# A change to a kernel

A Trainium2 kernel in raw Bass. Each change is traced through the code before it is run; then its result is given, and at the end why.

## The inputs

From the reference program:

~~~python
D_MODEL = 1024
BATCH = 1
SEQ = 512
DEPTH = 1
GRID_W = 64
N_HEADS = 8
HEAD_DIM = 64
ATTN_WIDTH = N_HEADS * HEAD_DIM
CONV_WIDTH = D_MODEL // 2
CONV_K = 3
WIN_ROWS_MAX = 8
WIN_COLS = 16
Q_COL_BLOCK = 16
KEY_COL_SPAN = 32
D_FF = 4 * D_MODEL
EPS = 1e-6
NEG_INF = -1e30
PROJ_SPLITS = [ATTN_WIDTH, ATTN_WIDTH, ATTN_WIDTH, CONV_WIDTH, CONV_WIDTH, CONV_WIDTH, D_MODEL]
PROJ_WIDTH = 3 * ATTN_WIDTH + 3 * CONV_WIDTH + 2 * D_MODEL
DEPTH_2 = 2
N_A_LAYERS = DEPTH_2 // 2
N_B_LAYERS = DEPTH_2 - N_A_LAYERS
D_FF_2 = 2816
RMS_EPS = 1e-6
RWKV_HEAD = 64
RWKV_HEADS = D_MODEL // RWKV_HEAD
DECAY_LORA = 64
AAA_LORA = 64
GATE_LORA = 128
GN_EPS = 64e-5
ATT_HEAD = 64
Q_HEADS = D_MODEL // ATT_HEAD
KV_HEADS = 4
GROUP = Q_HEADS // KV_HEADS
WINDOW = 128
BLOCK = 128
KV_WIDTH = KV_HEADS * ATT_HEAD
MASK_VALUE = -1e30
_drawn_inputs = setup_inputs
def setup_inputs(seed=0):
    out = dict(first_inputs(seed))
    for name, value in second_inputs(seed + 1).items():
        if name != "x":
            out[name + "_2"] = value
    return out
def setup_inputs(seed=0):
    import zlib
    import numpy as np
    out = dict(_drawn_inputs(seed))
    spreads = {}
    factors = {'q_norm_g': 8.0,
     'k_norm_g': 8.0,
     'rwkv_w1_2': 8.0,
     'rwkv_w2_2': 8.0,
     'rwkv_gn_b_2': 3.492,
     'attn_b_q_2': 8.0}
    for name, (base, spread) in spreads.items():
        noise = np.random.default_rng([zlib.crc32(name.encode()), seed]).standard_normal(out[name].shape)
        drawn = base * np.exp(spread * noise) if base else spread * noise
        out[name] = __import__('jax').numpy.asarray(drawn.astype(out[name].dtype))
    for name, factor in factors.items():
        out[name] = (out[name] * factor).astype(out[name].dtype)
    return out
~~~

## The kernel

This version passes the check below. Parts that the changes do not touch are left out, as marked.

~~~python
from contextlib import ExitStack
import numpy as np
from concourse import mybir
from concourse.alu_op_type import AluOpType as ALU
F32 = mybir.dt.float32
F32R = mybir.dt.float32r
ACT = mybir.ActivationFunctionType
AX_X = mybir.AxisListType.X
P = 128
T = 512
D = 1024
NT = D // P
SLAB = 2048
EPS = 1e-6
GN_EPS = 64e-5
DECAY = float(np.exp(-0.5))
CH = 64
NCH = T // CH
# ... lines 19 to 25 stand in the diff
    out = []
    for c, n in enumerate(FFN_CHUNKS):
        out += [(f"ffn{f}_in{c}", n), (f"ffn{f}_out{c}", 4)]
    return out
_PARTS += _ffn_parts(0) + [("lora", 2), ("r", 4), ("k", 4), ("v", 4), ("rwkv_o", 4)] + _ffn_parts(1)
_PARTS += [("kv", 2)] + _ffn_parts(2) + [("q2", 4), ("o2", 4)] + _ffn_parts(3)
FIRST = {}
_n = 0
for _name, _k in _PARTS:
    FIRST[_name] = _n
# ... lines 36 to 45 left out
NVEC = _v
# ... lines 47 to 98 left out
def build(nc, x_in, stream, vec_in, cst_in, spread_in, restart_in, bias_in, mask_in, swa_in,
          x_out):
    ctx = ExitStack()
    with ctx:
# ... lines 103 to 106 left out
        w_raw = sb("w_raw", [P, 2, SLAB])
# ... lines 108 to 110 left out
        ybuf = sb("ybuf", [P, NT, T + 2])
        work = sb("work", [P, 24, T])
        scratch = sb("scratch", [P, 4, T])
        vecs = sb("vecs", [P, NVEC])
# ... lines 115 to 119 left out
        area = sb("area", [P, 32, T])
        base = nc.sbuf_base - 32 * T * 4
        act_hi = nc.alloc_sbuf_tensor_at("act_hi", [P, NT, T], F32R, offset=base)
        act_lo = nc.alloc_sbuf_tensor_at("act_lo", [P, NT, T], F32R, offset=base + 8 * T * 4)
        hid_hi = nc.alloc_sbuf_tensor_at("hid_hi", [P, NT, T], F32R, offset=base + 16 * T * 4)
        hid_lo = nc.alloc_sbuf_tensor_at("hid_lo", [P, NT, T], F32R, offset=base + 24 * T * 4)
        ps = ctx.enter_context(nc.psum_tensor("ps", [P, 8, 512], F32))
# ... lines 127 to 133 stand in the diff
            "gate_made", "hid_made", "tile_made",
            "qk_sq", "qk_sum", "qk_mean", "qk_root", "qk_recip", "qk_bcast", "qk_done",
            "at_s", "at_vblk", "at_vt", "at_max", "at_exp", "at_vtok", "at_p", "at_pt", "at_ptsb", "at_o", "at_osb",
            "branch_made", "merged_made", "conv_done", "out_stored",
            "t_made", "mix_made", "mix_hi", "mix_lo", "lora_mm", "lora_lo", "lora_out", "spilled",
            "duo_loaded", "v_loaded", "lora_g_out", "duo_vec", "kk_sq", "kk_sum", "kk_max", "kk_root", "kk_recip", "act_prep",
# ... lines 140 to 143 left out
            "pe_waited", "spread_loaded", "dve_free", "merged_hi",
        )}
        raw_loaded = (S["raw0_loaded"], S["raw1_loaded"])
        banks_free = (S["banks0_free"], S["banks1_free"])
        def c(name, a=0, n=None, p0=0, p1=P):
            n = n if n is not None else {"ident": 128, "ones": 128, "blk64": 128, "blk1": 128, "sel": 16}.get(name, 64)
            return cst[p0:p1, CST[name] + a:CST[name] + a + n]
        def vec(name, k=0):
            return vecs[:, VEC[name] + k:VEC[name] + k + 1]
        def pairs(t):
            return t[:, :, 0:T].rearrange("p (a b) t -> p a b t", b=2)
# ... lines 155 to 162 stand in the diff
        sinks = cst[:, NCST - 16:NCST]
        p_buf = yflat[:, 1536:3072].rearrange("p (b h k) -> p b h k", b=3, h=2)
        pt_buf = yflat[:, 3072:4096].rearrange("p (b h a k) -> p b h a k", b=2, h=2, a=2)
        vb_buf = scratch[:, 2, :].rearrange("p (b k) -> p b k", b=2)
        vt_buf = scratch[:, 3, :].rearrange("p (b a k) -> p b a k", b=2, a=2)
        NORMS = ["first", "mlp"]
# ... lines 169 to 201 left out
        STEPS = (16, 32)
# ... lines 203 to 253 left out
            return [work[64 * h:64 * h + 64, 20 + t // 16, 128 * n:128 * n + 128] for n in (max(b - 1, 0), b)]
        def swa_v(t, h, part):
            b = t % 4
            n = b if part else max(b - 1, 0)
            return work[:, 16 + n // 2, 256 * (n % 2) + 128 * (t // 16) + 64 * h:256 * (n % 2) + 128 * (t // 16) + 64 * h + 64]
# ... lines 259 to 269 stand in the diff
                for s in range(2):
                    sp.wait_ge(S["lo_made"], i * 2 + (s - 1))
                    sp.dma_start(w_raw[:, s, :], stream[i * 2 + s]).then_inc(raw_loaded[s], 16)
        @block.gpsimd
        def _(pool):
            tt = nc.gpsimd.tensor_tensor
            def lo(n, s):
                pool.wait_ge(S["hi_made"], n + 1)
                tt(w_lo[:, s, :], w_raw[:, s, :], w_hi[:, s, :].bitcast(F32), ALU.subtract).then_inc(S["lo_made"], 1)
            def split(first, end):
                with pool.Fori(0, (end - first) // 2) as i:
# ... lines 281 to 284 left out
            for name, n in POST_NO.items():
# ... lines 286 to 290 left out
                for k in range(NT):
                    pool.wait_ge(S["t_scaled"], NT * n + k + 1)
                    tt(x[:, k, :], x[:, k, :], work[:, k, :], ALU.add).then_inc(S["x_made"], 1)
        @block.tensor
        def _(pe):
            mm = nc.tensor.matmul
            def slab_start(first, i, s):
                pe.wait_ge(S["lo_made"], i * 2 + (first + s + 1))
                if first or not isinstance(i, int):
                    pe.wait_ge(banks_free[s], i + first // 2)
            def slab(first, i, s, hi, lo, kt=8, middle=None):
                slab_start(first, i, s)
                for m in range(2):
                    for k in range(kt):
                        inst = product(s, m, k, hi, lo, k == kt - 1)
                    if m == 0 and middle is not None:
                        middle()
                inst.then_inc(S["slab_mm"], 1)
# ... lines 309 to 315 left out
            def slabs(first, count, hi, lo, kt=8, begin=0):
                with pe.Fori(begin, count // 2) as i:
                    for s in range(2):
                        slab(first, i, s, hi, lo, kt=kt)
            def eager_slab(first, hi, lo, kt, wait_tile):
                slab_start(first, 0, 0)
                for k in range(kt):
                    wait_tile(k)
                    for m in range(2):
                        inst = product(0, m, k, hi, lo, k == kt - 1)
                inst.then_inc(S["slab_mm"], 1)
            def out_slabs(key, first, kt):
                eager_out(key, first, kt)
                slab(first, 0, 1, hid_hi, hid_lo, kt=kt)
                slabs(first, 4, hid_hi, hid_lo, kt=kt, begin=1)
            def eager_out(key, first, kt):
                def pair_made(k):
                    if k % 2 == 0:
                        pe.wait_ge(S["hid_made"], PAIR_STEPS[key] + k // 2 + 1)
# ... lines 335 to 340 stand in the diff
                if count > 2:
                    slabs(first, count, act_hi, act_lo, begin=1)
            def post_slabs(name, first, hi, lo, kt=8, eager=None):
                for i in range(2):
                    for s in range(2):
# ... lines 346 to 350 left out
                        else:
                            slab(first, i, s, hi, lo, kt=kt)
# ... lines 353 to 355 left out
            def wide_slab(first, s, hi, lo, k0):
                slab_start(first, 0, s)
                for m in range(4):
                    for k in range(4):
                        a = k * 512 + m * 128
                        wh, wl = w_hi[:, s, a:a + 128], w_lo[:, s, a:a + 128]
                        out = ps[:, 4 * s + m, :]
                        mm(out, wh, hi[:, k0 + k, :], start=(k == 0), stop=False)
                        mm(out, wh, lo[:, k0 + k, :], start=False, stop=False)
                        inst = mm(out, wl, hi[:, k0 + k, :], start=False, stop=(k == 3))
                inst.then_inc(S["slab_mm"], 1)
# ... lines 367 to 374 left out
            def spread_rms(name):
                pe.wait_ge(S["diag_made"], NORM[name] + 1)
                mm(ps[:, 5, :], c("ones"), scratch[:, 2, :], start=True, stop=True).then_inc(S["rstd_mm"], 1)
# ... lines 378 to 389 left out
            def attention(a, q_of, k_of, v_of):
                g0, steps = 16 * a, STEPS[a]
                for t in range(steps + 3):
                    if t < steps:
                        if t >= 2:
                            pe.wait_ge(S["at_max"], g0 + t - 1)
# ... lines 396 to 419 left out
                    if t >= 3:
                        u = t - 3
                        pe.wait_ge(S["at_ptsb"], g0 + u + 1)
                        if u:
                            pe.wait_ge(S["at_osb"], g0 + u)
# ... lines 425 to 452 left out
            def rwkv_duo(g, more):
# ... lines 454 to 501 left out
                    pe.wait_ge(S["sa_out"], g * NCH + (n + 1))
                    waited()
                    part(2, ch("bT"), of(sa_sb), False, True).then_inc(S["st_mm"], 1)
                    part(3 + n % 2, of(sa_sb), ch("RbT"), False, True).then_inc(S["y_mm"], 1)
                if more:
# ... lines 507 to 531 stand in the diff
                mm(ps[:, 5, :], c("ones"), scratch[:, 2, :], start=True, stop=True).then_inc(S["grstd_mm"], 1)
# ... lines 533 to 540 stand in the diff
                else:
                    slabs(FIRST[f"mlp_in{cn}"], 4, act_hi, act_lo)
                out_slabs(f"mlp{cn}", FIRST[f"mlp_out{cn}"], 8)
            ffn(0)
            for n in range(4):
                sums("mixer0_pre", n)
            spread_rms("mixer0_pre")
            n = FIRST["lora"]
            pe.wait_ge(S["lo_made"], n + 1)
            for j, (col, hi, lo) in enumerate(((0, act_hi, act_lo), (0, hid_hi, hid_lo), (128, act_hi, act_lo))):
# ... lines 551 to 557 left out
                inst.then_inc(S["lora_mm"] if j < 2 else S["slab_mm"], 1)
            pe.wait_ge(S["lora_lo"], 1)
            pe.wait_ge(S["lo_made"], n + 2)
            for j in range(24):
# ... lines 562 to 572 left out
                inst.then_inc(S["lora_mm"] if j < 23 else S["slab_mm"], 1)
            pe.wait_ge(S["banks1_free"], FIRST["r"] // 2)
            for name, j, hi, lo in (("r", 3, act_hi, act_lo), ("k", 4, hid_hi, hid_lo), ("v", 5, act_hi, act_lo)):
                eager_slab(FIRST[name], hi, lo, NT, lambda k: pe.wait_ge(S["mix_lo"], NT * j + k + 1))
# ... lines 577 to 582 left out
            pe.wait_ge(banks_free[0], FIRST["rwkv_o"] // 2)
            pe.wait_ge(banks_free[1], FIRST["rwkv_o"] // 2)
# ... lines 585 to 587 left out
            for m in range(NT):
# ... lines 589 to 591 left out
                mm(ps[:, 4 + m % 2, :], c("blk64"), work[:, m, :], start=True, stop=True).then_inc(S["gn_mean"], 1)
                if m:
                    pe.wait_ge(S["gn_sq"], m)
                    mm(ps[0:16, 6, :], c("sel", 16 * (m - 1)), scratch[:, (m - 1) % 2, :], start=(m == 1), stop=False).then_inc(S["gn_sum"], 1)
            pe.wait_ge(S["gn_sq"], NT)
            mm(ps[0:16, 6, :], c("sel", 16 * 7), scratch[:, 1, :], start=False, stop=True).then_inc(S["gn_sum"], 1)
            pe.wait_ge(S["gn_recip"], 1)
            for m in range(NT):
                if m >= 2:
                    pe.wait_ge(S["gn_scaled"], m - 1)
                mm(ps[:, 4 + m % 2, :], spread[0:16, 128 * m:128 * m + 128], rows16, start=True, stop=True).then_inc(S["gn_bcast"], 1)
            post_slabs("mixer0_post", FIRST["rwkv_o"], act_hi, act_lo,
                       eager=lambda: eager_slab(FIRST["rwkv_o"], act_hi, act_lo, NT, lambda k: pe.wait_ge(S["gn_lo"], k + 1)))
# ... lines 605 to 608 left out
            for s in range(2):
                pe.wait_ge(banks_free[s], FIRST["o2"] // 2)
# ... lines 611 to 621 left out
        def _(act):
            af = nc.scalar.activation
            def hi_next(first, i, s):
                act.wait_ge(raw_loaded[1 - s], (i + (first // 2 + s + 1 if s else first // 2 + 1)) * 16)
                if first + s or not isinstance(i, int):
                    act.wait_ge(S["slab_mm"], i * 2 + (first + s))
                nc.scalar.copy(w_hi[:, 1 - s, :], w_raw[:, 1 - s, :]).then_inc(S["hi_made"], 1)
            def slabs(first, count, body=None, head=None):
                def one(i, s, more=True, head=None):
                    if more:
                        hi_next(first, i, s)
                    if head is not None:
                        head()
                    if body is not None:
                        act.wait_ge(S["slab_mm"], i * 2 + (first + s + 1))
                        body(i, s)
                begin = 1 if head is not None else 0
                end = first + count == SLABS
                if begin:
                    one(0, 0, head=head)
                    one(0, 1)
                if count // 2 - end > begin:
                    with act.Fori(begin, count // 2 - end) as i:
                        one(i, 0)
                        one(i, 1)
                if end:
                    one(count // 2 - 1, 0)
                    one(count // 2 - 1, 1, more=False)
            def evacuated(end):
                for s in range(2):
                    act.wait_ge(banks_free[s], end // 2)
            def root(name):
                act.wait_ge(S["mean_made"], NORM[name] + 1)
                af(small[:, 4:8], small[:, 0:4], ACT.Sqrt).then_inc(S["root_made"], 1)
            def norm_of_x(name, x_ready=None):
                for n in range(4):
                    if x_ready is not None:
                        x_ready(2 * n + 1)
                    af(pairs(squares(name))[:, n], pairs(x)[:, n], ACT.Square).then_inc(S["sq_made"], 1)
                root(name)
            def pre(name, free, x_ready):
                act.wait_ge(S["slab_mm"], free)
                for k in range(NT):
                    x_ready(k)
                    af(act_hi[:, k, :], x[:, k, :], ACT.Copy, scale=vec(GAIN[name], k)).then_inc(S["uhi_made"], 1)
            def x_after(name):
                return lambda k: act.wait_ge(S["x_made"], NT * POST_NO[name] + k + 1)
            def x_after_slabs(first):
                return lambda k: act.wait_ge(banks_free[k // 2 % 2], first // 2 + k // 4 + 1)
# ... lines 671 to 676 left out
            def ffn(f, free, x_ready):
                pre(f"ffn{f}_pre", free, x_ready)
                for cn, n in enumerate(FFN_CHUNKS):
# ... lines 680 to 683 left out
                    begin = 0
                    if cn == 0:
# ... lines 686 to 689 left out
                        begin = 1
# ... lines 691 to 738 left out
                        nc.scalar.copy(work[:, tile, 128 * j:128 * j + 128], ps[:, 3, 0:128]).then_inc(S["at_osb"], 1)
# ... lines 740 to 753 left out
            def rwkv_act():
# ... lines 755 to 765 left out
                act.wait_ge(S["slab_mm"], n0 + 1)
                af(work[:, 2, :], ps[:, 2, :], ACT.Sigmoid).then_inc(banks_free[0], 1)
                hi_next(n0, 0, 1)
                act.wait_ge(S["lora_lo"], 1)
                for j in range(16):
                    kind, m = divmod(j, NT)
                    act.wait_ge(S["lora_mm"], j + 3)
                    af(work[:, j, :], ps[:, j % 4, :], ACT.Sigmoid, bias=vec(("w0", "a0")[kind], m)).then_inc(S["lora_out"], 1)
# ... lines 774 to 776 left out
                mix(3, lambda: act.wait_ge(S["slab_mm"], n0 + 1))
                act.wait_ge(banks_free[1], n0 // 2 + 1)
                act.dma_start(spill[G_], work[:, 16:24, :]).then_inc(S["spilled"], 16)
                def keep(tiles):
                    def body(i, s):
                        nc.scalar.copy(pairs(tiles)[:, i * 2 + s], banks(2 * s)).then_inc(banks_free[s], 1)
                    return body
                def before_r():
                    mix(4, lambda: act.wait_ge(S["slab_mm"], n0 + 2))
# ... lines 786 to 789 left out
                slabs(FIRST["k"], 4, keep(work[:, 8:16, :]), head=lambda: mix(5, lambda: act.wait_ge(S["slab_mm"], FIRST["k"])))
                evacuated(FIRST["k"] + 4)
                act.dma_start(spill[K_], work[:, 8:16, :]).then_inc(S["spilled"], 16)
                act.dma_start(spread[0:16, :], spread_in).then_inc(S["spread_loaded"], 16)
                act.dma_start(restart, restart_in).then_inc(S["spread_loaded"], 16)
                steps = prep_act(0)
                for n in range(4):
                    i, s = divmod(n, 2)
                    hi_next(FIRST["v"], i, s)
                    act.wait_ge(S["slab_mm"], FIRST["v"] + n + 1)
                    nc.scalar.copy(pairs(v_tiles)[:, n], banks(2 * s)).then_inc(banks_free[s], 1)
                    act.wait_ge(banks_free[s], FIRST["v"] // 2 + i + 1)
                    act.dma_start(pairs(spill[V_])[:, n], pairs(v_tiles)[:, n]).then_inc(S["spilled"], 16)
# ... lines 803 to 815 left out
                for m in range(NT):
# ... lines 817 to 819 left out
                    af(scratch[:, m % 2, :], work[:, m, :], ACT.Square).then_inc(S["gn_sq"], 1)
                act.wait_ge(S["gn_var"], 1)
                af(rows16b, rows16, ACT.Sqrt).then_inc(S["gn_root"], 1)
                for m in range(NT + 1):
                    if m < NT:
                        act.wait_ge(S["gn_scaled"], m + 1)
                        af(work[:, m, :], work[:, m, :], ACT.Identity, scale=vec("gn_g", m), bias=vec("gn_b", m)).then_inc(S["gn_affine"], 1)
                    if m:
                        act.wait_ge(S["gn_gated"], m)
                        nc.scalar.copy(act_hi[:, m - 1, :], work[:, m - 1, :]).then_inc(S["gn_hi"], 1)
                post_slabs("mixer0_post", FIRST["rwkv_o"])
            def load_v(g):
                act.dma_start(IN_V, pairs(spill[V_])[:, g]).then_inc(S["v_loaded"], 16)
            def prep_act(g):
                def load():
                    act.wait_ge(S["dve_free"], g + 1)
                    for tile, row in ((IN_LW, LW_), (IN_K, K_), (IN_A, A_), (IN_R, R_)):
                        act.dma_start(tile, pairs(spill[row])[:, g]).then_inc(S["duo_loaded"], 16)
                def kk():
                    act.wait_ge(S["duo_vec"], g + 1)
                    act.wait_ge(S["duo_loaded"], g * 64 + 64)
                    for q in range(2):
                        af(scratch[:, q, :], IN_K[:, q, :], ACT.Square, scale=duo_vec[:, q:q + 1]).then_inc(S["kk_sq"], 1)
# ... lines 843 to 848 left out
                def kk_norm():
                    act.wait_ge(S["kk_max"], g + 1)
                    af(rows16, rows16, ACT.Sqrt).then_inc(S["kk_root"], 1)
# ... lines 852 to 861 left out
            def duo_act(g, more):
# ... lines 863 to 867 left out
                act.dma_start(pairs(spill[BON_])[:, g], bonus_sb).then_inc(S["spilled"], 16)
# ... lines 869 to 872 left out
                for n in range(NCH):
                    act.wait_ge(S["sa_mm"], g * NCH + (n + 1))
                    af(sa_sb, ps[:, 1, 0:128], ACT.Copy, scale=-1.0).then_inc(S["sa_out"], 1)
                    if n in steps:
                        steps[n]()
                    act.wait_ge(S["y_mm"], g * NCH + (n + 1))
                    nc.scalar.copy(y_to[:, :, 64 * n:64 * n + 64], ps[:, 3 + n % 2, 0:128].rearrange("p (q t) -> p q t", q=2)).then_inc(S["y_out"], 1)
                if more:
                    act.wait_ge(S["y_out"], (g + 1) * NCH)
# ... lines 882 to 920 stand in the diff
            ffn(0, FIRST["mlp_out3"], x_after_slabs(FIRST["mlp_out3"]))
            rwkv_act()
            ffn(1, FIRST["ffn1_in0"], x_after("mixer0_post"))
            pre("kv", FIRST["kv"], x_after("ffn1_post"))
            slabs(FIRST["kv"], 2, head=lambda: norm_of_x("kv"))
            ffn(2, FIRST["ffn2_in0"], lambda k: None)
            pre("mixer1_pre", FIRST["q2"], x_after("ffn2_post"))
            def q2_head():
                norm_of_x("mixer1_pre")
                act.dma_start(work[:, 18, :].rearrange("p (b k) -> p b k", b=2), swa_in).then_inc(S["swa_loaded"], 16)
            slabs(FIRST["q2"], 4, head=q2_head)
            act.wait_ge(S["vtok_mm"], 1)
            nc.scalar.copy(work[:, 16:18, :], ps[:, 4:6, :]).then_inc(S["vtok_out"], 1)
            attention(1, None)
            for k in range(NT):
                act.wait_ge(S["at_osb"], STEPS[0] + STEPS[1])
                nc.scalar.copy(act_hi[:, k, :], work[:, k, :]).then_inc(S["merged_hi"], 1)
# ... lines 938 to 943 left out
        def _(dve):
            tt = nc.vector.tensor_tensor
            stt = nc.vector.scalar_tensor_tensor
            ts = nc.vector.tensor_scalar
            copy = nc.vector.tensor_copy
            def norm(name, factor=1.0):
                r = NORM[name]
                dve.wait_ge(S["sum_mm"], 4 * (r + 1))
                ts(small[:, 0:4], ps[:, 4, 0:4], EPS, None, ALU.add).then_inc(S["mean_made"], 1)
                dve.wait_ge(S["root_made"], r + 1)
                nc.vector.reciprocal(small[:, 8:12], small[:, 4:8])
                dve.drain()
# ... lines 956 to 961 left out
            def pre(name):
                for k in range(NT):
                    dve.wait_ge(S["uhi_made"], NT * SPLIT_NO[name] + k + 1)
                    stt(out=act_lo[:, k, :], in0=x[:, k, :], scalar=vec(GAIN[name], k), in1=act_hi[:, k, :].bitcast(F32),
                        op0=ALU.mult, op1=ALU.subtract).then_inc(S["ulo_made"], 1)
                norm(name)
                keep_rms()
            def keep_rms():
                copy(scratch[:, 3, :], ps[:, 5, :])
                dve.drain()
# ... lines 972 to 977 left out
            def slabs(first, count, body):
                with dve.Fori(0, count // 2) as i:
                    for s in range(2):
                        dve.wait_ge(S["slab_mm"], i * 2 + (first + s + 1))
                        body(i, s)
            def scaled(dst, s):
                return tt(dst, banks(2 * s), rms2, ALU.mult)
            def add_to(acc):
                def body(i, s):
                    a = pairs(acc)[:, i * 2 + s]
                    tt(a, banks(2 * s), a, ALU.add).then_inc(banks_free[s], 1)
                return body
            def ffn(f):
                pre(f"ffn{f}_pre")
                for cn, n in enumerate(FFN_CHUNKS):
                    first = FIRST[f"ffn{f}_in{cn}"]
                    g0 = 11 * f + sum(FFN_CHUNKS[:cn]) // 2
                    with dve.Fori(0, n // 2) as i:
                        dve.drain()
                        dve.wait_ge(S["slab_mm"], i * 2 + (first + 1))
                        scaled(work[:, 8:10, :], 0).then_inc(banks_free[0], 1)
                        dve.wait_ge(S["slab_mm"], i * 2 + (first + 2))
                        scaled(work[:, 10:12, :], 1).then_inc(banks_free[1], 1)
                        dve.drain()
# ... lines 1002 to 1004 left out
                        dve.drain()
                        tt(pairs(hid_lo)[:, i], work[:, 10:12, :], pairs(hid_hi)[:, i].bitcast(F32), ALU.subtract).then_inc(S["hid_made"], 1)
                    first += n
                    if cn == 0:
                        slabs(first, 4, lambda i, s: copy(pairs(ybuf)[:, i * 2 + s], banks(2 * s)).then_inc(banks_free[s], 1))
# ... lines 1010 to 1012 left out
            def attention(a, heads_bias):
                g0, steps = 16 * a, STEPS[a]
                for t in range(steps + 1):
                    if t < steps:
# ... lines 1017 to 1021 left out
                        dve.drain()
                        nc.vector.tensor_reduce(small[:, 20 + 2 * b:22 + 2 * b], p_buf[:, t % 3, :, :], AX_X, ALU.max)
                        dve.drain()
                        if a == 1:
                            tt(small[:, 20 + 2 * b:22 + 2 * b], small[:, 20 + 2 * b:22 + 2 * b], sinks[:, 2 * (t // 4):2 * (t // 4) + 2], ALU.max)
                            dve.drain()
                        ts(small[:, 12 + 2 * b:14 + 2 * b], small[:, 20 + 2 * b:22 + 2 * b], -1.0, None, ALU.mult).then_inc(S["at_max"], 1)
                    if t >= 1:
                        g, b = g0 + t - 1, (t - 1) % 2
                        dve.wait_ge(S["at_exp"], g + 1)
                        if a == 1:
                            tt(small[:, 16 + 2 * b:18 + 2 * b], small[:, 16 + 2 * b:18 + 2 * b], small[:, 24 + 2 * b:26 + 2 * b], ALU.add)
                            dve.drain()
                        nc.vector.reciprocal(small[:, 28 + 2 * b:30 + 2 * b], small[:, 16 + 2 * b:18 + 2 * b])
                        dve.drain()
# ... lines 1037 to 1039 left out
            def rwkv_dve():
# ... lines 1041 to 1080 left out
                dve.wait_ge(S["spread_loaded"], 48)
# ... lines 1082 to 1084 left out
                dve.wait_ge(S["slab_mm"], FIRST["rwkv_o"])
# ... lines 1086 to 1088 left out
                for m in range(NT):
                    dve.wait_ge(S["gn_mean"], m + 1)
                    tt(work[:, m, :], work[:, m, :], ps[:, 4 + m % 2, :], ALU.subtract).then_inc(S["gn_d"], 1)
                dve.wait_ge(S["gn_sum"], NT)
                ts(rows16, ps[0:16, 6, :], 1 / 64, GN_EPS, ALU.mult, ALU.add).then_inc(S["gn_var"], 1)
                dve.wait_ge(S["gn_root"], 1)
                nc.vector.reciprocal(rows16, rows16b).then_inc(S["gn_recip"], 1)
                for m in range(NT + 1):
# ... lines 1097 to 1099 left out
                    if m:
# ... lines 1101 to 1103 left out
                        dve.drain()
                        tt(w, w, work[:, 16 + m - 1, :], ALU.mult).then_inc(S["gn_gated"], 1)
                        dve.wait_ge(S["gn_hi"], m)
                        tt(act_lo[:, m - 1, :], w, act_hi[:, m - 1, :].bitcast(F32), ALU.subtract).then_inc(S["gn_lo"], 1)
                slabs(FIRST["rwkv_o"], 4, lambda i, s: copy(pairs(ybuf)[:, i * 2 + s], banks(2 * s)).then_inc(banks_free[s], 1))
# ... lines 1109 to 1113 left out
            def prep_dve(g):
# ... lines 1115 to 1125 left out
                def kk_max():
                    dve.wait_ge(S["kk_sum"], g + 1)
                    ts(rows16, ps[0:16, 5, :], 1e-24, None, ALU.max).then_inc(S["kk_max"], 1)
                    dve.wait_ge(S["act_prep"], g * 3 + 1)
                    tt(kb, IN_K, kb, ALU.mult)
                def recip():
                    dve.wait_ge(S["kk_root"], g + 1)
                    nc.vector.reciprocal(rows16, rows16).then_inc(S["kk_recip"], 1)
                def products():
                    dve.drain()
                    for q in range(2):
                        stt(out=TMP["rk"][q], in0=IN_R[:, q, :], scalar=duo_vec[:, 4 + q:5 + q], in1=TMP["k"][q], op0=ALU.mult, op1=ALU.mult)
                    dve.drain()
# ... lines 1139 to 1141 left out
            def duo_dve(g, more):
# ... lines 1143 to 1145 left out
                dve.drain()
                tt(work[:, 14:16, :], work[:, 12:14, :], IN_A, ALU.mult)
                dve.drain()
# ... lines 1149 to 1155 left out
                dve.drain()
                dve.wait_ge(S["spilled"], g * 32 + SPILLED)
                for j, (name, _, _, m) in enumerate(JOBS):
                    for q in range(2):
# ... lines 1160 to 1164 left out
                        elif name == "X":
                            tt(chunks(TMP["X"][q]), chunks(p), mask(m), ALU.mult)
                            dve.drain()
# ... lines 1168 to 1179 left out
                dve.drain()
# ... lines 1181 to 1183 left out
                for n in range(NCH):
                    dve.wait_ge(S["rhs_mm"], g * NCH + (n + 1))
                    copy(rhs_sb, ps[:, 0, 0:128]).then_inc(S["rhs_out"], 1)
                    dve.drain()
# ... lines 1188 to 1191 left out
                    dve.drain()
                    dve.wait_ge(S["st_mm"], g * NCH + (n + 1))
                    for q in range(2):
                        inst = stt(out=state[:, (n + 1) % 2, 64 * q:64 * q + 64], in0=ps[:, 2, 64 * q:64 * q + 64],
                                   scalar=grown[q][:, n, 64:65], in1=old_sb[:, 64 * q:64 * q + 64], op0=ALU.mult, op1=ALU.add)
                    inst.then_inc(S["st_out"], 1)
# ... lines 1198 to 1228 stand in the diff
                dve.drain()
                for n in (1, 2):
# ... lines 1231 to 1256 stand in the diff
                tile, j = divmod(t, 4)
                return na_bias[:, 2 * tile:2 * tile + 2, 256 * NA_CLASS[j]:256 * NA_CLASS[j] + 256]
            attention(0, bias_of)
            dve.wait_ge(S["at_osb"], STEPS[0])
            for j in range(4):
                o = work[:, j, :].rearrange("p (j r c) -> p r j c", j=4, r=8)
                copy(hid_hi[:, j, :].rearrange("p (r j c) -> p r j c", j=4, r=8), o)
            dve.drain()
            for j in range(4):
                o = work[:, j, :].rearrange("p (j r c) -> p r j c", j=4, r=8)
                inst = tt(hid_lo[:, j, :].rearrange("p (r j c) -> p r j c", j=4, r=8), o,
                          hid_hi[:, j, :].rearrange("p (r j c) -> p r j c", j=4, r=8).bitcast(F32), ALU.subtract)
            inst.then_inc(S["branch_made"], 1)
            n0 = FIRST["gates"]
            diagonal(1.0).then_inc(S["gdiag_made"], 1)
            dve.wait_ge(S["grstd_mm"], 1)
            keep_rms()
            for n, acc in enumerate((ybuf, work)):
                with dve.Fori(0, 2) as i:
                    for s in range(2):
                        dve.drain()
# ... lines 1278 to 1292 stand in the diff
                def relu2(i, s):
                    scaled(work[:, 8:10, :], s).then_inc(banks_free[s], 1)
                    dve.drain()
                    for out in (pairs(hid_hi)[:, i * 2 + s], work[:, 10:12, :]):
                        stt(out=out, in0=work[:, 8:10, :], scalar=0.0, in1=work[:, 8:10, :], op0=ALU.max, op1=ALU.mult)
                    dve.drain()
                    tt(pairs(hid_lo)[:, i * 2 + s], work[:, 10:12, :], pairs(hid_hi)[:, i * 2 + s].bitcast(F32),
                       ALU.subtract).then_inc(S["hid_made"], 1)
                    dve.drain()
                slabs(FIRST[f"mlp_in{cn}"], 4, relu2)
                slabs(FIRST[f"mlp_out{cn}"], 4, add_to(x))
# ... lines 1304 to 1307 left out
            def biased(dst, b, s):
                scaled(dst, s)
                dve.drain()
                return tt(dst, dst, b.unsqueeze(2).broadcast_to([P, 2, T]), ALU.add)
            for s in range(2):
                dve.wait_ge(S["slab_mm"], FIRST["kv"] + s + 1)
                at = VEC["b_kv"] + 2 * s
                biased(work[:, 20 + 2 * s:22 + 2 * s, :], vecs[:, at:at + 2], s).then_inc(banks_free[s], 1)
            ffn(2)
            pre("mixer1_pre")
            with dve.Fori(0, 2) as i:
                for s in range(2):
                    dve.wait_ge(S["slab_mm"], i * 2 + (FIRST["q2"] + s + 1))
                    q = pairs(work)[:, i * 2 + s]
                    biased(q, vecs[:, VEC["b_q"]:VEC["b_q"] + 8].rearrange("p (a b) -> p a b", b=2)[:, i * 2 + s], s)
                    dve.drain()
                    ts(q, q, 0.125, None, ALU.mult).then_inc(banks_free[s], 1)
            dve.wait_ge(S["swa_loaded"], 16)
# ... lines 1326 to 1332 stand in the diff
                for s in range(2):
                    dve.wait_ge(S["slab_mm"], i * 2 + (FIRST["o2"] + s + 1))
                    b = vecs[:, VEC["b_o"]:VEC["b_o"] + 8].rearrange("p (a b) -> p a b", b=2)[:, i * 2 + s]
                    tt(pairs(ybuf)[:, i * 2 + s], banks(2 * s), b.unsqueeze(2).broadcast_to([P, 2, T]), ALU.add).then_inc(banks_free[s], 1)
            post("mixer1_post", 1.0)
            ffn(3)
def stream_of(a):
    out = np.zeros((SLABS, P, SLAB), np.float32)
    def put(name, w, width=256, tiles=None):
        kt = w.shape[0] // P
        v = w.reshape(kt, P, w.shape[1] // width, width).transpose(2, 1, 0, 3)
# ... lines 1344 to 1350 stand in the diff
    put("w_o", a["w_o"][0])
    for cn in range(4):
        put(f"mlp_in{cn}", a["w_mlp_in"][0][:, 1024 * cn:1024 * cn + 1024])
        put(f"mlp_out{cn}", a["w_mlp_out"][0][1024 * cn:1024 * cn + 1024])
    for f in range(4):
        wi, wo = a["ffn_w_in_2"][f // 2, f % 2], a["ffn_w_out_2"][f // 2, f % 2]
        t0 = 0
        for cn, n in enumerate(FFN_CHUNKS):
            g = wi[:, P * t0:P * (t0 + n)].reshape(D, n // 2, 256)
            u = wi[:, 2816 + P * t0:2816 + P * (t0 + n)].reshape(D, n // 2, 256)
            put(f"ffn{f}_in{cn}", np.stack([g, u], 2).reshape(D, n * 256))
# ... lines 1362 to 1408 left out
~~~

## The check

Each version is built for the chip and then run in the instruction-level simulator with its race detector on. The run must end, and the outputs must be finite and agree with the reference within bounds. A version can fail by a data race, a semaphore race, a deadlock, NaN or inf, wrong values, a read of memory that it has not written, or a refusal by the build. The simulator fills memory that was never written with NaN and refuses most reads of bytes that still belong to an earlier tile.

## Change 1, to the kernel above

~~~diff
--- before.py
+++ after.py
@@ -19,7 +19,7 @@
 FFN_TILES = 22
 FFN_CHUNKS = (8, 8, 6)
 MASKED = -1e30
-_PARTS = [("qkvconv", 12), ("attn_branch", 2), ("conv_branch", 2), ("gates", 8), ("w_o", 4)]
+_PARTS = [("convqkv", 12), ("conv_branch", 2), ("attn_branch", 2), ("gates", 8), ("w_o", 4)]
 for _c in range(4):
     _PARTS += [(f"mlp_in{_c}", 4), (f"mlp_out{_c}", 4)]
 def _ffn_parts(f):
@@ -127,7 +127,7 @@
         spill = nc.dram_tensor("spill", [8, P, NT, T], F32).ap()
         R_, K_, V_, LW_, A_, G_, Y_, BON_ = range(8)
         S = {n: sem(n) for n in (
-            "consts_loaded", "x_loaded", "bias_loaded", "raw0_loaded", "raw1_loaded", "hi_made", "lo_made", "slab_mm",
+            "vecs_loaded", "consts_loaded", "x_loaded", "x2_loaded", "bias_loaded", "raw0_loaded", "raw1_loaded", "hi_made", "lo_made", "slab_mm",
             "banks0_free", "banks1_free",
             "sq_made", "sum_mm", "mean_made", "root_made", "diag_made", "rstd_mm", "u_made", "uhi_made", "ulo_made",
             "t_scaled", "x_made", "sig_made", "gdiag_made", "grstd_mm",
@@ -155,8 +155,11 @@
         def banks(a, n=2):
             return ps[:, a:a + n, :]
         yflat = ybuf[:].rearrange("p k t -> p (k t)")
+        spread0 = area[:, 26:28, :].rearrange("p k t -> p (k t)")
+        def qk_squares(j):
+            return area[:, (16 if j < 4 else 20) + j, :]
         spread, rows16, restart = yflat[:, 0:1024], yflat[0:16, 1024:1536], yflat[:, 1536:2048]
-        rows16b = scratch[0:16, 3, :]
+        rows16b = scratch[0:16, 2, :]
         MIX = (1, 4, 5, 0, 2, 3)
         def u_now(k):
             return ybuf[:, k, 1:T + 1]
@@ -259,11 +262,12 @@
         block = ctx.enter_context(nc.Block())
         @block.sync
         def _(sp):
+            sp.dma_start(vecs[:], vec_in).then_inc(S["vecs_loaded"], 16)
+            sp.dma_start(w_raw[:, 0, :], stream[0]).then_inc(raw_loaded[0], 16)
+            sp.dma_start(x[:, 0:4, :], x_in[:, 0:4, :]).then_inc(S["x_loaded"], 16)
+            sp.dma_start(x[:, 4:8, :], x_in[:, 4:8, :]).then_inc(S["x2_loaded"], 16)
+            sp.dma_start(w_raw[:, 1, :], stream[1]).then_inc(raw_loaded[1], 16)
             sp.dma_start(cst[:], cst_in).then_inc(S["consts_loaded"], 16)
-            sp.dma_start(vecs[:], vec_in).then_inc(S["consts_loaded"], 16)
-            sp.dma_start(x[:], x_in).then_inc(S["x_loaded"], 16)
-            for s in range(2):
-                sp.dma_start(w_raw[:, s, :], stream[s]).then_inc(raw_loaded[s], 16)
             sp.dma_start(work[:, 12:24, :], bias_in).then_inc(S["bias_loaded"], 16)
             sp.dma_start(area[:, 24:26, :].rearrange("p k t -> p (k t)")[:, 0:768], mask_in).then_inc(S["bias_loaded"], 16)
             with sp.Fori(1, SLABS // 2) as i:
@@ -335,6 +339,8 @@
                 eager_slab(first, hid_hi, hid_lo, kt, pair_made)
             def pre_slabs(name, first, count):
                 eager_slab(first, act_hi, act_lo, NT, lambda k: pe.wait_ge(S["ulo_made"], NT * SPLIT_NO[name] + k + 1))
+                if name == "first":
+                    pe.wait_ge(S["consts_loaded"], 16)
                 for n in range(4):
                     sums(name, n)
                 slab(first, 0, 1, act_hi, act_lo, middle=lambda: spread_rms(name))
@@ -507,25 +513,38 @@
                     kk_spread(g + 1)
                 pe.wait_ge(S["st_out"], (g + 1) * (NCH + 1))
                 pe.wait_ge(S["y_out"], (g + 1) * NCH)
-            pe.wait_ge(S["consts_loaded"], 32)
-            pre_slabs("first", 0, 12)
-            pe.wait_ge(S["conv_done"], 1)
-            for j in range(8):
-                pe.wait_ge(S["qk_sq"], j + 1)
-                mm(ps[0:16, 4, :], c("sel", 16 * j), scratch[:, j % 2, :], start=(j == 0), stop=(j == 7)).then_inc(S["qk_sum"], 1)
-            pe.wait_ge(S["qk_recip"], 1)
-            pe.wait_ge(S["spread_loaded"], 16)
-            for j in range(8):
-                if j >= 2:
-                    pe.wait_ge(S["qk_done"], j - 1)
-                mm(ps[:, 6 + j % 2, :], spread[0:16, 128 * j:128 * j + 128], rows16, start=True, stop=True).then_inc(S["qk_bcast"], 1)
+            pre_slabs("first", 0, 6)
+            slabs(6, 4, act_hi, act_lo)
+            def qk_sums():
+                for j in range(8):
+                    if j % 2 == 0:
+                        pe.wait_ge(S["qk_sq"], j // 2 + 1)
+                    inst = mm(ps[0:16, 4, :], c("sel", 16 * j), qk_squares(j), start=(j == 0), stop=(j == 7))
+                inst.then_inc(S["qk_sum"], 1)
+            def qk_spread(j):
+                if j >= 4:
+                    pe.wait_ge(S["qk_done"], j - 3)
+                mm(ps[:, 4 + j % 4, :], spread0[0:16, 128 * j:128 * j + 128], rows16, start=True, stop=True).then_inc(S["qk_bcast"], 1)
+            def qk_spread_q():
+                pe.wait_ge(S["qk_recip"], 1)
+                pe.wait_ge(S["spread_loaded"], 16)
+                for j in range(4):
+                    qk_spread(j)
+            slab(10, 0, 0, act_hi, act_lo, middle=qk_sums)
+            slab(10, 0, 1, act_hi, act_lo, middle=qk_spread_q)
+            for j in range(4, 8):
+                qk_spread(j)
             pe.wait_ge(S["qk_done"], 8)
+            for s in range(2):
+                pe.wait_ge(banks_free[s], 6)
             attention(0, na_q, na_k, None)
+            pe.wait_ge(S["at_osb"], STEPS[0])
+            pe.wait_ge(S["at_max"], STEPS[0])
+            for s in range(2):
+                wide_slab(FIRST["conv_branch"], s, hid_hi, hid_lo, 4)
             for s in range(2):
                 pe.wait_ge(S["branch_made"], 1)
                 wide_slab(FIRST["attn_branch"], s, hid_hi, hid_lo, 0)
-            for s in range(2):
-                wide_slab(FIRST["conv_branch"], s, hid_hi, hid_lo, 4)
             def spread_again():
                 pe.wait_ge(banks_free[1], FIRST["gates"] // 2)
                 pe.wait_ge(S["gdiag_made"], 1)
@@ -533,8 +552,9 @@
             slab(FIRST["gates"], 0, 0, act_hi, act_lo, middle=spread_again)
             slab(FIRST["gates"], 0, 1, act_hi, act_lo)
             slabs(FIRST["gates"], 8, act_hi, act_lo, begin=1)
-            pe.wait_ge(S["merged_made"], 1)
-            slabs(FIRST["w_o"], 4, act_hi, act_lo)
+            eager_slab(FIRST["w_o"], hid_hi, hid_lo, NT, lambda k: pe.wait_ge(S["merged_made"], k // 2 + 1))
+            slab(FIRST["w_o"], 0, 1, hid_hi, hid_lo)
+            slabs(FIRST["w_o"], 4, hid_hi, hid_lo, begin=1)
             for cn in range(4):
                 if cn == 0:
                     pre_slabs("mlp", FIRST["mlp_in0"], 4)
@@ -882,39 +902,42 @@
                     act.dma_start(pairs(spill[Y_])[:, g], y_sb).then_inc(S["spilled"], 16)
                     act.wait_ge(S["st_out"], (g + 1) * (NCH + 1))
                     act.wait_ge(S["spilled"], g * 32 + (SPILLED + 32))
-            act.wait_ge(S["consts_loaded"], 32)
+            act.wait_ge(S["vecs_loaded"], 16)
             act.wait_ge(raw_loaded[0], 16)
             nc.scalar.copy(w_hi[:, 0, :], w_raw[:, 0, :]).then_inc(S["hi_made"], 1)
-            act.wait_ge(S["x_loaded"], 16)
             for k in range(NT):
+                if k % 4 == 0:
+                    act.wait_ge(S["x2_loaded"] if k else S["x_loaded"], 16)
                 af(act_hi[:, k, :], x[:, k, :], ACT.Copy, scale=vec(GAIN["first"], k)).then_inc(S["uhi_made"], 1)
-            slabs(0, 12, head=lambda: norm_of_x("first"))
-            evacuated(6)
-            for j in range(8):
-                if j >= 2:
-                    act.wait_ge(S["qk_sum"], j - 1)
-                else:
-                    act.wait_ge(S["conv_done"], 1)
-                af(scratch[:, j % 2, :], work[:, j, :], ACT.Square).then_inc(S["qk_sq"], 1)
+            slabs(0, 6, head=lambda: norm_of_x("first"))
+            act.wait_ge(S["conv_done"], 1)
+            def square_qk(i, s):
+                act.wait_ge(banks_free[s], i + 4)
+                af(pairs(area)[:, i * 4 + (8 + s)], pairs(work)[:, i * 2 + s], ACT.Square).then_inc(S["qk_sq"], 1)
+            slabs(6, 4, square_qk)
+            act.dma_start(spread0[0:16, :], spread_in).then_inc(S["spread_loaded"], 16)
+            hi_next(10, 0, 0)
             act.wait_ge(S["qk_mean"], 1)
             af(rows16b, rows16, ACT.Sqrt).then_inc(S["qk_root"], 1)
-            act.wait_ge(S["conv_done"], 1)
-            act.dma_start(spread[0:16, :], spread_in).then_inc(S["spread_loaded"], 16)
+            hi_next(10, 0, 1)
+            evacuated(12)
             attention(0, None)
             act.wait_ge(S["branch_made"], 1)
             def branch(i, s, dst):
                 nc.scalar.copy(dst[:, 4 * s:4 * s + 4], ps[:, 4 * s:4 * s + 4, :]).then_inc(banks_free[s], 1)
+            slabs(FIRST["conv_branch"], 2, lambda i, s: branch(i, s, work))
             slabs(FIRST["attn_branch"], 2, lambda i, s: branch(i, s, ybuf[:, :, 0:T]))
-            slabs(FIRST["conv_branch"], 2, lambda i, s: branch(i, s, work))
             def gates(i, s):
                 act.wait_ge(banks_free[s], i + (FIRST["gates"] // 2 + 1))
                 af(scratch[:, 0:2, :], scratch[:, 0:2, :], ACT.Sigmoid).then_inc(S["sig_made"], 1)
-            slabs(FIRST["gates"], 8, gates)
-            for k in range(NT):
-                act.wait_ge(S["tile_made"], k + 1)
-                nc.scalar.copy(act_hi[:, k, :], ybuf[:, k, 0:T]).then_inc(S["merged_hi"], 1)
+            def gates_and_hi(i, s):
+                gates(i + 2, s)
+                act.wait_ge(S["tile_made"], i * 2 + (s + 1))
+                nc.scalar.copy(pairs(hid_hi)[:, i * 2 + s], pairs(ybuf)[:, i * 2 + s]).then_inc(S["merged_hi"], 1)
+            slabs(FIRST["gates"], 4, gates)
+            slabs(FIRST["gates"] + 4, 4, gates_and_hi)
             slabs(FIRST["w_o"], 4)
-            pre("mlp", FIRST["mlp_in0"], x_after_slabs(FIRST["w_o"]))
+            pre("mlp", FIRST["w_o"], x_after_slabs(FIRST["w_o"]))
             for cn in range(4):
                 slabs(FIRST[f"mlp_in{cn}"], 4, head=(lambda: norm_of_x("mlp")) if cn == 0 else None)
                 slabs(FIRST[f"mlp_out{cn}"], 4)
@@ -1198,31 +1221,26 @@
                 dve.wait_ge(S["y_mm"], (g + 1) * NCH)
             for q in range(2):
                 nc.vector.memset(ybuf[:, 4:8, q * (T + 1):q * (T + 1) + 1], 0.0)
-            dve.wait_ge(S["consts_loaded"], 32)
-            dve.wait_ge(S["bias_loaded"], 32)
+            dve.wait_ge(S["vecs_loaded"], 16)
             ts(gains8[:, 0:1], vec("q_norm_g"), 0.125, None, ALU.mult)
             na_bias = work[:, 12:24, :].rearrange("p k t -> p (k t)").rearrange("p (h k) -> p h k", h=8)
             na_mask = area[:, 24:26, :].rearrange("p k t -> p (k t)")[:, 0:768]
             pre("first")
-            with dve.Fori(0, 3) as i:
-                for s in range(2):
-                    dve.wait_ge(S["slab_mm"], i * 2 + (s + 1))
-                    scaled(pairs(work)[:, i * 2 + s], s).then_inc(banks_free[s], 1)
             for s in range(2):
-                dve.wait_ge(S["slab_mm"], 7 + s)
+                dve.wait_ge(S["slab_mm"], 1 + s)
                 scaled(pairs(ybuf)[:, s], s).then_inc(banks_free[s], 1)
             for s in range(2):
-                dve.wait_ge(S["slab_mm"], 9 + s)
+                dve.wait_ge(S["slab_mm"], 3 + s)
                 scaled(ybuf[:, 4 + 2 * s:6 + 2 * s, 1:T + 1], s).then_inc(banks_free[s], 1)
+            dve.wait_ge(S["bias_loaded"], 32)
             tt(na_bias, na_bias, na_mask.unsqueeze(1).broadcast_to([P, 8, 768]), ALU.add)
             for s in range(2):
-                dve.wait_ge(S["slab_mm"], 11 + s)
+                dve.wait_ge(S["slab_mm"], 5 + s)
                 z = ybuf[:, 4 + 2 * s:6 + 2 * s, 1:T + 1]
                 scaled(scratch[:, 0:2, :], s).then_inc(banks_free[s], 1)
                 dve.drain()
                 tt(z, scratch[:, 0:2, :], z, ALU.mult)
                 dve.drain()
-            dve.drain()
             for j in range(4):
                 z = ybuf[:, 4 + j, :]
                 ts(area[:, 16 + j, :], z[:, 0:T], vec("conv_w", j), None, ALU.mult)
@@ -1231,26 +1249,36 @@
                     stt(out=area[:, 16 + j, :], in0=z[:, n:n + T], scalar=vec("conv_w", 4 * n + j), in1=area[:, 16 + j, :],
                         op0=ALU.mult, op1=ALU.add)
                     dve.drain()
-            dve.wait_ge(S["slab_mm"], 12)
             tt(area[:, 16:20, :], area[:, 16:20, :], ybuf[:, 0:4, 0:T], ALU.mult)
             dve.drain()
             copy(hid_hi[:, 4:8, :], area[:, 16:20, :])
             dve.drain()
             tt(hid_lo[:, 4:8, :], area[:, 16:20, :], hid_hi[:, 4:8, :].bitcast(F32), ALU.subtract).then_inc(S["conv_done"], 1)
-            dve.wait_ge(S["qk_sum"], 8)
+            with dve.Fori(0, 2) as i:
+                for s in range(2):
+                    dve.wait_ge(S["slab_mm"], i * 2 + (7 + s))
+                    scaled(pairs(work)[:, i * 2 + s], s).then_inc(banks_free[s], 1)
+            def v_pair(s):
+                dve.wait_ge(S["slab_mm"], 11 + s)
+                scaled(pairs(work)[:, 4 + s], s).then_inc(banks_free[s], 1)
+            dve.wait_ge(S["qk_sum"], 1)
+            dve.drain()
             ts(rows16, ps[0:16, 4, :], 1 / 64, EPS, ALU.mult, ALU.add).then_inc(S["qk_mean"], 1)
             dve.wait_ge(S["qk_root"], 1)
             nc.vector.reciprocal(rows16, rows16b).then_inc(S["qk_recip"], 1)
+            v_pair(0)
             for j in range(8):
+                if j == 4:
+                    v_pair(1)
                 dve.wait_ge(S["qk_bcast"], j + 1)
                 if j < 4:
                     tt(scratch[:, j % 2, :].rearrange("p (j r c) -> p j r c", j=4, r=8),
                        work[:, j, :].rearrange("p (r j c) -> p j r c", j=4, r=8),
-                       ps[:, 6 + j % 2, :].rearrange("p (r j c) -> p j r c", j=4, r=8), ALU.mult)
+                       ps[:, 4 + j % 4, :].rearrange("p (r j c) -> p j r c", j=4, r=8), ALU.mult)
                     dve.drain()
                     inst = ts(work[:, j, :], scratch[:, j % 2, :], gains8[:, 0:1], None, ALU.mult)
                 else:
-                    inst = stt(out=work[:, j, :], in0=work[:, j, :], scalar=vec("k_norm_g"), in1=ps[:, 6 + j % 2, :],
+                    inst = stt(out=work[:, j, :], in0=work[:, j, :], scalar=vec("k_norm_g"), in1=ps[:, 4 + j % 4, :],
                                op0=ALU.mult, op1=ALU.mult)
                 inst.then_inc(S["qk_done"], 1)
             def bias_of(t):
@@ -1278,15 +1306,13 @@
                         dve.wait_ge(S["slab_mm"], i * 2 + (n0 + 4 * n + s + 1))
                         scaled(scratch[:, 0:2, :], s).then_inc(banks_free[s], 1)
                         dve.wait_ge(S["sig_made"], i * 2 + (4 * n + s + 1))
-                        a = pairs(acc)[:, i * 2 + s]
+                        a, y = pairs(acc)[:, i * 2 + s], pairs(ybuf)[:, i * 2 + s]
                         tt(a, scratch[:, 0:2, :], a, ALU.mult)
-            dve.drain()
-            for k in range(NT):
-                tt(ybuf[:, k, 0:T], ybuf[:, k, 0:T], work[:, k, :], ALU.add).then_inc(S["tile_made"], 1)
-            for k in range(NT):
-                dve.wait_ge(S["merged_hi"], k + 1)
-                inst = tt(act_lo[:, k, :], ybuf[:, k, 0:T], act_hi[:, k, :].bitcast(F32), ALU.subtract)
-            inst.then_inc(S["merged_made"], 1)
+                        if n == 1:
+                            dve.drain()
+                            tt(y, y, a, ALU.add).then_inc(S["tile_made"], 1)
+                            dve.wait_ge(S["merged_hi"], i * 2 + (s + 1))
+                            tt(pairs(hid_lo)[:, i * 2 + s], y, pairs(hid_hi)[:, i * 2 + s].bitcast(F32), ALU.subtract).then_inc(S["merged_made"], 1)
             slabs(FIRST["w_o"], 4, add_to(x))
             pre("mlp")
             for cn in range(4):
@@ -1326,7 +1352,7 @@
             swa_mask = work[:, 18, :].rearrange("p (b k) -> p b k", b=2)
             attention(1, lambda t: swa_mask[:, min(t % 4, 1), :].unsqueeze(1).broadcast_to([P, 2, 256]))
             for k in range(NT):
-                dve.wait_ge(S["merged_hi"], NT + k + 1)
+                dve.wait_ge(S["merged_hi"], 4 + k + 1)
                 inst = tt(act_lo[:, k, :], work[:, k, :], act_hi[:, k, :].bitcast(F32), ALU.subtract)
             inst.then_inc(S["branch_made"], 1)
             with dve.Fori(0, 2) as i:
@@ -1344,7 +1370,7 @@
         n = FIRST[name]
         out[n:n + v.shape[0], :, 0:kt * width] = v.reshape(v.shape[0], P, kt * width)
     w_in = a["w_in"][0]
-    put("qkvconv", w_in[:, 0:3072])
+    put("convqkv", np.concatenate([w_in[:, 1536:3072], w_in[:, 0:1536]], 1))
     put("gates", w_in[:, 3072:5120])
     put("attn_branch", a["w_attn_branch"][0], 512)
     put("conv_branch", a["w_conv_branch"][0], 512)
~~~

### Trace

1. Hunks in order.
- Stream: `qkvconv` becomes `convqkv` (12 slabs, conv first); `conv_branch` precedes `attn_branch`.
- Semaphores: adds `vecs_loaded`, `x2_loaded`.
- Views: `spread0 = area[:, 26:28, :]`; `qk_squares(j)` gives area tiles 16-19 and 24-27; `rows16b` moves from scratch 3 to scratch 2.
- Sync: load order changes, x is split into halves.
- PE: consts wait moves into `pre_slabs`; 6 conv slabs, 4 q/k slabs, 2 v slabs with `qk_sums` and `qk_spread_q` in the middles; spread output in banks 4-7; conv branch before attention branch; `w_o` reads `hid_hi`/`hid_lo` eagerly.
- ACT: squares go into `area` through `square_qk`, then the `spread0` DMA; `gates_and_hi`; `pre("mlp")` waits on `FIRST["w_o"]`.
- DVE: conv first, then q/k, `v_pair`, merge inside the gates loop, `merged_hi` offset 4 in layer B.
- `put("convqkv")` reorders the columns.

2. Loads. ACT waits `vecs_loaded` 16, `raw_loaded[0]` 16, then `x_loaded` at k=0 and `x2_loaded` at k=4. `vecs` is written before ACT's scales. DVE waits `vecs_loaded` before `gains8`. Each half of x has its own semaphore, so neither 16 can be met by the other DMA's partial increments. PE waits `consts_loaded` 16 before `sums("first", n)`, and one DMA now increments it. DVE's use of constants in the norm follows `sum_mm`, hence PE's wait. Closed.

3. Column order. The old first six slabs held columns 0-1535, the next six 1536-3071. The new concatenation puts 1536:3072 first. DVE reads conv at `slab_mm` 1-6 and q/k at 7-10, v at 11-12. The mapping of pairs is unchanged: `pairs(work)` 0-3 then 4, 5. Values agree.

4. Does the ACT/DVE/PE order deadlock around slab 6? ACT `slabs(0, 6)` on its last trip prepares slab 6 in slot 0. It then waits `conv_done`, which needs `slab_mm` 6; PE slab 5 has w_hi from the trip before. PE slab 6 runs, slab 7 waits for `hi_next(6, 0, 0)`, issued after `conv_done`. DVE then scales slab 6 and increments `banks_free[0]` to 4, which `square_qk(0, 0)` awaits as i+4=4. For i=1, s=1 the count is 5, supplied by slab 9. No cycle here.

5. Slabs 10 and 11. `hi_next(6, 1, 1)` prepares slab 10. PE slab 10 needs `banks_free[0]` 5, supplied. `qk_sums` in its middle needs `qk_sq` up to 4, supplied by four Squares. DVE reads bank 4 after `qk_sum` 1, ACT takes the root after `qk_mean`, DVE gives `qk_recip`. `hi_next(10, 0, 0)` has prepared slab 11. PE's middle of slab 11 spreads j=0-3 into banks 4-7, then j=4 waits `qk_done` 1. DVE reaches `v_pair(1)` after j=3, with slab 11 finishing without it. Live.

6. The square buffers. `pairs(area)[:, i * 4 + (8 + s)]`: i=0 gives pairs 8, 9, tiles 16-19; i=1 gives pairs 12, 13, tiles 24, 25 and 26, 27. `qk_squares(j)` for j=4..7 is 24..27. The views match. Tiles 16-19 were the conv temporary and 24-25 the mask; DVE finished both before `conv_done`, which ACT awaits. That part closes.

7. Now the question of who else writes tiles 26 and 27. `spread0 = area[:, 26:28, :]` is exactly those tiles, and `spread0[0:16, :]` covers partitions 0-15 of all 1024 columns. ACT issues, in order:
`af(pairs(area)[:, 13], pairs(work)[:, 3], ACT.Square).then_inc(S["qk_sq"], 1)` (i=1, s=1), then directly
`act.dma_start(spread0[0:16, :], spread_in).then_inc(S["spread_loaded"], 16)`.
No wait stands between them. After the loop's last trip the only waits passed were `slab_mm` 10 and `banks_free[1]` 5, both before that Square.

8. Could some line order the DMA after PE's read? PE reads tiles 26 and 27 in `qk_sums` at j=6 and 7, after `qk_sq` reaches 4, inside slab 10. `qk_sum` rises only after that. ACT first learns of it by `qk_mean`, awaited after the DMA and `hi_next(10, 0, 0)`. PE's `spread_loaded` wait orders only its later reads of `spread0`. So the DMA write and PE's reads of partitions 0-15 are unordered. The constants `sel` contract over all 128 partitions, so those rows matter.

9. Is the DMA at least ordered after the Square of pair 13? The Trainium skill's PSUM page separates engine instructions from what the sequencer handles, which waits for earlier dispatch rather than completion. The DMA is issued from ACT's sequencer and moves on the SDMA engines; no semaphore on `qk_sq` precedes it. The write-after-write pair is unordered too. The removed code put `spread` in `ybuf`, apart from its square buffers, so the overlap is new.

10. Remaining places. `rows16b` in scratch 2: ACT writes it after `qk_mean`, long after `spread_rms` consumed the diagonal, and `rms2` in scratch 3 survives for `v_pair`, assuming the unprinted `rms2` reads the copy made by `keep_rms`. `rows16` lies in ybuf tiles 1-2, whose conv use ended on DVE; a drain precedes. Conv branch banks: PE awaits `at_osb` and `at_max` 16 before overwriting eight banks; ACT's copy to `work` awaits `branch_made`, after DVE read `work`.

11. Merge: DVE pair p awaits `merged_hi` p+1, ACT copies after `tile_made` p+1, and PE awaits `merged_made` k//2+1. Four increments remain in `merged_hi`, matching `4 + k + 1`. `act_hi` for the MLP is overwritten after `slab_mm` `FIRST["w_o"]`, the end of the gates. These hold.

12. Weighing. The `spread0` DMA lands on the square tiles 26-27 without waiting for either their producer or PE's reads. The conflict exists on every schedule for the race detector, and comes early, before attention. Wrong values could follow if it went unflagged, but the race is met first. The forecast is a data race on `area[0:16, 26:28, :]`.

Verdict before the run: it fails with a data race (chance of passing: 4 in 100).

### Result

The version failed with a data race.

~~~text
RaceCondition: Single-core race (core 0)
WRITE(area) without proper synchronization with prior op WRITE(area) which is Activation instruction #28, but this WRITE is only synchronized with Activation instructions through #25. The current op is SDMA packets on HWDGE queue of Activation (qActDynamicHW) engines 0,1,2,3,4,5,6,7,8,9,10,11,12,13,14,15 (#0 on engine 0).
Prior Instruction I-12417 : ACT Activation out=[dt.float32@area_set:R[Activation_tmp_12415][[16384, 128], [1, 1024]]] in=[dt.float32@work_set:R[Activation_tmp_12407][[12288, 128], [1, 1024]], 0, 1, 0] func=ActivationFunctionType.Square  update:S[qk_sq]++1
Current Instruction I-12420 : ACT DMACopy out=[dt.float32@area_set+13312:[[16384, 16], [1, 1024]]] in=[dt.float32@spread_in_set:[[1024, 16], [1, 1024]]] queue=qActDynamicHW mode=Copy oob_is_err=True cce_op=AluOpType.bypass single_packet=False ant_dge_precooked=True  update:S[spread_loaded]+=16
~~~

## Trying a fix

Steps 7 to 9 found it: I-12420 is the `spread0` DMA, I-12417 (#28) the last `square_qk` Square on tiles 26 and 27, ordered only through #25. The DMA must follow PE's reads too; behind `qk_mean`, both are covered without delaying `hi_next(10, 0, 0)`.

~~~diff
--- before.py
+++ after.py
@@ -916,7 +916,7 @@
                 af(pairs(area)[:, i * 4 + (8 + s)], pairs(work)[:, i * 2 + s], ACT.Square).then_inc(S["qk_sq"], 1)
             slabs(6, 4, square_qk)
-            act.dma_start(spread0[0:16, :], spread_in).then_inc(S["spread_loaded"], 16)
             hi_next(10, 0, 0)
             act.wait_ge(S["qk_mean"], 1)
+            act.dma_start(spread0[0:16, :], spread_in).then_inc(S["spread_loaded"], 16)
             af(rows16b, rows16, ACT.Sqrt).then_inc(S["qk_root"], 1)
             hi_next(10, 0, 1)
~~~

`qk_mean` follows `qk_sum`, which follows PE's last square read and `qk_sq` 4, so both conflicts with the DMA are ordered. No cycle arises: slab 10 needs no `spread0`, and slab 11's middle waits for `spread_loaded` after its weights were prepared. The count stays 16, and 48 later. The remaining risk is a fault hidden by the early stop, in unprinted attention lines or the new scratch 2 use; the printed orders look sound. Chance of passing: 82 in 100.

The patched version passed the check.

The run confirms that issuing the DMA behind `qk_mean` removes the reported race and hides no further fault in this check; the patched version was not run on a chip. The patch cures the fault and keeps `spread0` on the square tiles. It gives up the overlap of the spread load with `qk_sums`. No second place with the slip shows in the printed lines.

## Why change 1 failed

The rule comes from the message: a write by the SDMA engines is ordered only after those ACT compute instructions whose completion a passed wait or an explicit drain shows, whatever stands earlier in ACT's program.

Before the change two things protected these lines. The squares went to `scratch` while `spread` lay in `ybuf`, and the DMA stood behind waits on `qk_mean` and `conv_done`. The change both moved the buffer onto the squares and moved the DMA ahead of `qk_mean`.

A chip would be at risk too. The Trainium skill's DMA page says semaphore waits happen on the issuing sequencer before dispatch, and here none covers the Square. PE's reads in `qk_sums` are equally unordered with the DMA, so spread data could enter the sums, or the Square could overwrite the spread. Which would happen is not run.

The trace in hindsight. The forecast of the trace was right. Steps 7 and 9 decided it. Step 8's second conflict, DMA against PE's reads, is not in the message; the patched version orders it too, because `qk_mean` follows `qk_sum`.

Two side statements are false. Step 4: "PE slab 5 has w_hi from the trip before"; `one(2, 0)` prepares slab 5 in the same last trip as slab 6. Step 7: "the only waits passed were `slab_mm` 10 and `banks_free[1]` 5"; `hi_next(6, 1, 1)` also waits `raw_loaded[0]` 96 and `slab_mm` 9, neither covering the Square.

The pass of the patched version bears out the liveness claims of steps 4 and 5 in the simulator. Step 10's `rms2` rested on an unprinted line.

To carry over. When a change moves a DMA destination onto a buffer that a compute loop also writes, map both to tile numbers and find a wait, before the DMA is issued, that covers the last writer and the last reader, directly or through a chain of waits as `qk_mean` does; standing later on the same queue is no such wait.
